# A change to a kernel

A Trainium2 kernel in raw Bass. Each change is traced through the code before it is run; then its result is given, and at the end why.

## The inputs

From the reference program:

~~~python
D_MODEL = 1024
BATCH = 1
SEQ = 512
DEPTH = 1
N_Q_HEADS = 8
N_KV_HEADS = 2
GROUP = N_Q_HEADS // N_KV_HEADS
HEAD_DIM = 64
ROT_DIM = HEAD_DIM // 4
ROPE_THETA = 500000.0
WINDOW = 128
ATTN_BLOCK = 128
ATTN_WIDTH = N_Q_HEADS * HEAD_DIM
KV_WIDTH = N_KV_HEADS * HEAD_DIM
HGRN_HEADS = 4
HGRN_KEY_DIM = 128
HGRN_VAL_DIM = 128
HGRN_KEY_WIDTH = HGRN_HEADS * HGRN_KEY_DIM
HGRN_WIDTH = HGRN_HEADS * HGRN_VAL_DIM
HGRN_CHUNK = 64
IN_SIZES = (ATTN_WIDTH, KV_WIDTH, KV_WIDTH,
            HGRN_KEY_WIDTH, HGRN_KEY_WIDTH, HGRN_WIDTH, HGRN_WIDTH,
            D_MODEL, D_MODEL)
IN_WIDTH = sum(IN_SIZES)
N_GROUPS = 4
EXPERTS_PER_GROUP = 8
N_EXPERTS = N_GROUPS * EXPERTS_PER_GROUP
TOP_K = 2
EXPERT_FF = 512
MOE_BLOCK = 128
NORM_EPS = 1e-6
CHUNK = 64
N_LEFT_CHUNKS = 8
BAND = (N_LEFT_CHUNKS + 1) * CHUNK
D_MIX = D_MODEL
D_ATTN = D_MIX // 2
N_HEADS = D_ATTN // HEAD_DIM
D_POOL = D_MIX - D_ATTN
POOL_WINDOWS = (2, 4, 8, 16)
N_POOL_GROUPS = len(POOL_WINDOWS)
def setup_inputs(seed=0):
    out = dict(first_inputs(seed))
    for name, value in second_inputs(seed + 1).items():
        if name != "x":
            out[name + "_2"] = value
    return out
def setup_inputs(seed=0):
    import zlib
    import numpy as np
    out = dict(_drawn_inputs(seed))
    spreads = {}
    factors = {'q_norm_w': 4.597,
     'k_norm_w': 7.335,
     'attn_sinks': 63.709,
     'hgrn_norm_w': 2.784,
     'b_router_group': 3.224,
     'q_norm_2': 7.971,
     'k_norm_2': 7.968}
    for name, (base, spread) in spreads.items():
        noise = np.random.default_rng([zlib.crc32(name.encode()), seed]).standard_normal(out[name].shape)
        drawn = base * np.exp(spread * noise) if base else spread * noise
        out[name] = __import__('jax').numpy.asarray(drawn.astype(out[name].dtype))
    for name, factor in factors.items():
        out[name] = (out[name] * factor).astype(out[name].dtype)
    return out
~~~

## The kernel

This version passes the check below. Parts that the changes do not touch are left out, as marked.

~~~python
from contextlib import ExitStack
import concourse.bass as bass
from concourse import mybir
ALU = mybir.AluOpType
ACT = mybir.ActivationFunctionType
AX = mybir.AxisListType
F32 = mybir.dt.float32
F32R = mybir.dt.float32r
I32 = mybir.dt.int32
U32 = mybir.dt.uint32
T, D, NB = 512, 1024, 4
EPS = 1e-6
# ... lines 13 to 26 left out
class Eng:
    def __init__(self, sem):
        self.sem, self.n, self.seen, self.items = sem, 0, {}, []
    def op(self, fn, *deps, inc=True):
# ... lines 31 to 33 left out
        self.items.append(("op", waits, fn, (self.sem, 1) if inc else None))
        return (self.sem, self.n) if inc else None
    def dma(self, fn, slot, *deps):
        waits = self.waits(deps)
        slot[1] += 16
        self.items.append(("op", waits, fn, (slot[0], 16)))
# ... lines 40 to 63 left out
        self.at = 0
        self.lo, self.hi = 0, 8
    def span(self, lo, hi):
        self.lo, self.hi, self.at = lo, hi, lo
    def take(self, n=1):
        for _ in range(16):
            b = self.at
            if b % n == 0 and b + n <= self.hi and not any(self.held[b:b + n]):
                break
            self.at = self.at + 1 if self.at + 1 < self.hi else self.lo
        else:
            raise ValueError("no bank is free")
        self.at = b + n if b + n < self.hi else self.lo
        return self.hold(b, n)
    def hold(self, b, n=1):
        for i in range(b, b + n):
            assert not self.held[i]
            self.held[i] = True
        return b, [self.free[b + i] for i in range(n)]
    def give(self, b, tok, n=1):
        for i in range(n):
            self.free[b + i] = tok
            self.held[b + i] = False
# ... lines 87 to 127 left out
    def take(self, key):
        u = self.taken
        assert self.plan[u][0] == key, (self.plan[u][0], key)
        self.split_to(u + self.nh)
        self.taken += 1
        _, _, kc, n = self.plan[u]
        h = self.hi[u % self.nh][:, 0:kc * n].rearrange("p (k n) -> p k n", k=kc)
        l = self.lo[u % self.nh][:, 0:kc * n].rearrange("p (k n) -> p k n", k=kc)
        return u, h, l, self.sp[u]
# ... lines 137 to 176 left out
INP = [("qa", 0, 512), ("kv", 512, 768), ("qh", 768, 1280), ("fh", 1280, 1792), ("ih", 1792, 2304),
       ("gh", 2304, 2816), ("za0", 2816, 3328), ("za1", 3328, 3840), ("zb0", 3840, 4352), ("zb1", 4352, 4864)]
# ... lines 179 to 195 left out
def program(nc, I, out):
# ... lines 197 to 203 left out
    def at(name, off, shape, dt=F32):
        n = 4
        for s in shape[1:]:
            n *= s
        o = arena + int(off * KB)
        assert o % 32 == 0 and o + n <= end, (name, off, n, end - arena)
        return nc.alloc_sbuf_tensor_at(name, shape, dt, offset=o)
    with ctx:
        def sem(name):
            return ctx.enter_context(nc.semaphore(name))
        def slot(name):
            return [sem(name), 0]
        PS = ctx.enter_context(nc.psum_tensor("PS", [128, 8, 512], F32))
# ... lines 217 to 224 left out
        x_sb = at("x_sb", 0, [128, NB, D])
        C1 = at("C1", 16, [128, NC1])
        SM = at("SM", 19.25, [128, 176])
# ... lines 228 to 231 left out
        n1c, n2c, f1c, mxc, f2c = (SM[:, 8 * i:8 * i + 8] for i in range(5))
# ... lines 233 to 237 left out
        ss4, ms4, sd4, rs4 = (SM[:, 92 + 4 * i:96 + 4 * i] for i in range(4))
# ... lines 239 to 241 left out
        wt = SM[:, 132:140]
# ... lines 243 to 246 left out
        s_pe, s_act, s_dve, s_pool, s_sp = (sem("s_" + n) for n in ("pe", "act", "dve", "pool", "sp"))
        g.pe, g.act, g.dve, g.pool, g.sp = Eng(s_pe), Eng(s_act), Eng(s_dve), Eng(s_pool), Eng(s_sp)
        g.banks = Banks()
        engs = ("pe", "act", "dve", "pool", "sp")
        wslots = [slot(f"s_w{i}") for i in range(4)]
# ... lines 252 to 258 stand in the diff
        pool = lambda *a, **k: g.pool.op(*a, **k)
        def mm(o, l, r, st, sp, *deps, inc=False):
            return pe(lambda e: e.matmul(o, l, r, start=st, stop=sp), *deps, inc=inc)
        def tr(o, i, *deps, inc=False):
            return pe(lambda e: e.transpose(o, i, ident), *deps, inc=inc)
        def tt(o, a, b, op, *deps, on=dve):
            return on(lambda e: e.tensor_tensor(o, a, b, op), *deps)
        def ts(o, a, s1, s2, op0, op1, *deps, on=dve):
            if op1 is None:
                return on(lambda e: e.tensor_scalar(o, a, s1, None, op0), *deps)
            return on(lambda e: e.tensor_scalar(o, a, s1, s2, op0, op1), *deps)
        def stt(o, a, s, b, op0, op1, *deps):
            return dve(lambda e: e.scalar_tensor_tensor(out=o, in0=a, scalar=s, in1=b, op0=op0, op1=op1), *deps)
        def af(o, i, f, *deps, scale=1.0, bias=0.0, acc=None):
            if acc is not None:
                return act(lambda e: e.activation(o, i, f, bias=bias, scale=scale, accum_out=acc), *deps)
            return act(lambda e: e.activation(o, i, f, bias=bias, scale=scale), *deps)
        def red(o, i, op, *deps):
            return dve(lambda e: e.tensor_reduce(o, i, AX.X, op), *deps)
        def cp(o, i, *deps):
            return dve(lambda e: e.tensor_copy(o, i), *deps)
        def acp(o, i, *deps):
            return act(lambda e: e.copy(o, i), *deps)
        def rcp(o, i, *deps):
            return dve(lambda e: e.reciprocal(o, i), *deps)
        def bc(a, axis, shape):
            return a.unsqueeze(axis).broadcast_to(shape)
        def hilo(h, l, src, *deps):
            a = acp(h, src, *deps)
            b = tt(l, src, h.bitcast(F32), ALU.subtract, a, *deps)
            return [a, b]
# ... lines 290 to 292 left out
        HNW = at("HNW", 30.5, [128, 128])
        POS = at("POS", 31, [128, 4], I32)
# ... lines 295 to 304 stand in the diff
        cdma(M1[:, :], I["c_m1"])
        cdma(MK[:, :], I["c_mask"])
# ... lines 307 to 331 stand in the diff
            for ui in range(nu):
                u, h, l, tok = st.take(key)
                kc = h.shape[1]
                for i in range(nbk):
                    n = h.shape[2] if orient == "a" else 512
                    fr = g.banks.hold(i)[1] if ui == 0 else None
                    o = PS[:, i, 0:n]
                    for kk in range(kc):
                        k = k0 + kk
                        s0 = ui == 0 and kk == 0
                        s1 = ui == nu - 1 and kk == kc - 1
                        dp = [tok, fr if s0 else None, xdeps[k]]
                        if orient == "a":
                            xa, xb = xh[:, k, i * 128:i * 128 + 128], xl[:, k, i * 128:i * 128 + 128]
                            mm(o, xa, h[:, kk, :], s0, False, dp)
                            mm(o, xa, l[:, kk, :], False, False)
                            t = mm(o, xb, h[:, kk, :], False, s1, inc=kk == kc - 1)
                        else:
                            wh, wl = h[:, kk, i * 128:i * 128 + 128], l[:, kk, i * 128:i * 128 + 128]
                            mm(o, wh, xh[:, k, :], s0, False, dp)
                            mm(o, wh, xl[:, k, :], False, False)
                            t = mm(o, wl, xh[:, k, :], False, s1, inc=kk == kc - 1)
                    if i == nbk - 1:
                        st.done(u, t)
                    if ui == nu - 1:
                        g.banks.give(i, evac(i, i, t))
                    g.last = t
                    yield
                k0 += kc
        def dense(*a):
            for _ in dense_steps(*a):
# ... lines 363 to 378 stand in the diff
        qT = at("qT", 108, [128, 4, T])
        kT = at("kT", 116, [128, 2, T])
# ... lines 381 to 383 left out
        attnT = at("attnT", 132, [128, 4, T])
# ... lines 385 to 387 left out
        ANG, KF, CS, SN = (at(n, 128 + 0.125 * i, [128, 4, 8]) for i, n in enumerate(("ANG", "KF", "CSt", "SNt")))
# ... lines 389 to 399 left out
        t2 = ts(CS[:, :, :], ANG[:, :, :], 1.5707963267948966, None, ALU.add, None, t)
        t2 = ts(KF[:, :, :], CS[:, :, :], 3.141592653589793, -6.283185307179586, ALU.is_gt, ALU.mult, t2)
        t2 = tt(CS[:, :, :], CS[:, :, :], KF[:, :, :], ALU.add, t2)
        t2 = ts(CS[:, :, :], CS[:, :, :], 3.1415925, -3.1415925, ALU.min, ALU.max, t2)
        t_rope = [af(SIN[:, :, :], SN[:, :, :], ACT.Sin, t), af(COS[:, :, :], CS[:, :, :], ACT.Sin, t2)]
        l0, l1 = lbr[:, 0:4], lbr[:, 4:8]
        lm, le0, le1, lsum, lb, oml = (lbs[:, 4 * i:4 * i + 4] for i in range(6))
# ... lines 407 to 414 left out
        t_lb = ts(oml, lb, -1.0, 1.0, ALU.mult, ALU.add, t)
# ... lines 416 to 431 left out
        t_at = []
        def attention():
            t_ss = []
            t_prev = [None, None]
            for i in range(NB):
                a = af(sq[:, i % 2, :], qkn[:, i, :, :].rearrange("p h d -> p (h d)"), ACT.Square, t_q, t_prev[i % 2])
                r = red(QS[:, i * 10:i * 10 + 10], sq[:, i % 2, :].rearrange("p (h d) -> p h d", h=10), ALU.add, a)
                t_prev[i % 2] = r
                t_ss.append(r)
# ... lines 441 to 452 stand in the diff
            sb_ = bc(SIN[:, :, :], 2, [128, 4, 10, 8])
            a1 = tt(R[0][:, :, :, :], x1, cb, ALU.mult, t_n, t_rope)
            a2 = tt(R[1][:, :, :, :], x2, sb_, ALU.mult, t_n, t_rope)
            a3 = tt(R[2][:, :, :, :], x2, cb, ALU.mult, t_n)
            a4 = tt(R[3][:, :, :, :], x1, sb_, ALU.mult, t_n)
# ... lines 458 to 469 stand in the diff
                    t = tr(PS[:, b, i * 128:i * 128 + 128], qkn[:, i, 2 * j:2 * j + 2, :].rearrange("p h d -> p (h d)"),
                           t_r, fr, inc=i == 3)
# ... lines 472 to 478 stand in the diff
                    t = tr(PS[:, b, i * 128:i * 128 + 128], kd[:, i, j, :], t_kd, fr, inc=i == 3)
# ... lines 480 to 486 stand in the diff
                n, j = it // 2, it % 2
                W = 256 if n else 128
                k0 = (n - 1) * 128 if n else 0
                s = sA[it % 2][:, :, 0:W]
                c = SS[:, 20 * (it % 2):20 * (it % 2) + 20]
                mx, es, l, nm = c[:, 0:4], c[:, 4:8], c[:, 8:12], c[:, 12:16]
                b, fr = g.banks.take(2)
                for par in range(2):
                    for jj in range(2):
                        pr = 2 * j + jj
# ... lines 497 to 510 left out
            def weights(st_):
                n, j, W, s, c, te = st_
                it = 2 * n + j
                t5 = tt(c[:, 8:12], c[:, 8:12], c[:, 4:8], ALU.add, te)
                t5 = rcp(c[:, 16:20], c[:, 8:12], t5)
                t6 = tt(s, s, bc(c[:, 16:20], 2, [128, 4, W]), ALU.mult, t5, te)
                ev = []
                for kb in range(W // 128):
                    b, fr = g.banks.take()
                    for hh in range(4):
                        t = tr(PS[:, b, hh * 128:hh * 128 + 128], s[:, hh, kb * 128:kb * 128 + 128], t6, fr, inc=hh == 3)
                    a = acp(pTb[it % 2][:, kb, :, :].rearrange("p h q -> p (h q)"), PS[:, b, :], t, t_pT[it % 2])
                    g.banks.give(b, a)
                    ev.append(a)
                t_sfree[it % 2] = ev
                return ev
            def values(st_, ev):
                n, j, W, s, c, te = st_
                it, nkb = 2 * n + j, W // 128
                b, fr = g.banks.take()
                for par in range(2):
                    for kb in range(nkb):
                        t = mm(PS[par * 64:par * 64 + 64, b, 0:256], vn[:, n - nkb + 1 + kb, j * 64:j * 64 + 64],
                               pTb[it % 2][:, kb, 2 * par:2 * par + 2, :].rearrange("p h q -> p (h q)"), kb == 0,
                               kb == nkb - 1, ev, t_v, fr, inc=kb == nkb - 1)
                t_pT[it % 2] = t
                a = acp(attnT[:, 2 * j:2 * j + 2, n * 128:n * 128 + 128],
# ... lines 538 to 553 stand in the diff
        def ev_qh(i, b, t):
# ... lines 555 to 579 stand in the diff
        def ev_z(i, b, t):
# ... lines 581 to 589 stand in the diff
            KE = [at("KE0", 104, [128, T]), at("KE1", 106, [128, T])]
            AT = [at("AT0", 108, [128, T]), at("AT1", 110, [128, T])]
            ho = at("ho", 112, [128, 4, NB, 128])
            St = at("St", 120, [128, 128])
            QB = at("QB", 120.5, [128, T])
            KN = at("KN", 122.5, [128, 3, 128])
            TK = nc.alloc_sbuf_tensor_at("TK", [128, T], F32, offset=spare)
            hss = at("hss", 31.5, [128, 16])
            eb = at("eb", 31.5625, [128, 4])
# ... lines 599 to 604 stand in the diff
                tk = af(E[h % 2][:, :], bb[:, h, :], ACT.Copy, t_fg[h], lns[h], t_attn, tE[h % 2], scale=-1.0, bias=1.0)
                t = dve(lambda e, h=h: e.tensor_tensor_scan(bb[:, h, :], M1[:, 256:768], kh[:, h, :], 0.0, ALU.mult, ALU.add),
                        lns[h], t_c, tk)
                tc_ = cp(kh[:, h, :], E[h % 2][:, :], tk, t)
# ... lines 609 to 615 stand in the diff
                nb = T // (2 * hw)
                bv = bb[:, h, :].rearrange("p (n w) -> p n w", w=2 * hw)
                t = tt(e_[:, :].rearrange("p (n w) -> p n w", w=2 * hw), bv,
# ... lines 619 to 637 stand in the diff
            def place(h, lv, b, t):
                av = AT[h % 2][:, :].rearrange("p (c t) -> p c t", c=4)
                a = dve(lambda e: e.copy_predicated(
                    av, bc(MK[:, lv * 128:lv * 128 + 128], 1, [128, 4, 128]),
                    PS[:, b, :].rearrange("p (c t) -> p c t", c=4)), t, tA[h % 2], t_c)
# ... lines 643 to 648 stand in the diff
                tb0 = [scans[h], kks[h]]
                t1 = af(QB[:, :], b3, ACT.Exp, tb0, s_free[0])
                bv = b3.rearrange("p (n w) -> p n w", w=128)
                t = tt(TK[:, :].rearrange("p (n w) -> p n w", w=128), bv, bv[:, :, 127:128].broadcast_to([128, 4, 128]),
# ... lines 653 to 732 stand in the diff
        WR = at("WR", 29, [128, 8, 36])
        BR = at("BR", 30.25, [128, 36])
        s_r = slot("s_r")
        g.pool.dma(lambda e: e.dma_start(n2b[:, :], I["norm2_w"].partition_broadcast(128)[:, 0, :]), s_r, g.hgrn_end,
                   t_attn, t_gs)
        g.pool.dma(lambda e: e.dma_start(WR[:, :, :], I["w_router"]), s_r)
        g.pool.dma(lambda e: e.dma_start(BR[:, :], I["b_router"].partition_broadcast(128)[:, 0, :]), s_r)
        t_r = (s_r[0], s_r[1])
        aTh, aTl = at("aTh", 96, [128, 4, T], F32R), at("aTl", 104, [128, 4, T], F32R)
        t_aT = []
        for c in range(4):
            t_aT.append(hilo(aTh[:, c, :], aTl[:, c, :], attnT[:, c, :], t_attn, g.hgrn_end))
        zr = [at(f"zr{i}", 112 + 2 * i, [128, 512]) for i in range(8)]
        mTh, mTl = at("mTh", 32, [128, 8, T], F32R), at("mTl", 48, [128, 8, T], F32R)
        s_zr = [slot(f"s_zr{i}") for i in range(8)]
        t_mT, t_zfree = [], [None] * 8
        for c in range(2):
            zl = []
            for i in range(4):
                for w in range(2):
# ... lines 753 to 758 stand in the diff
                return ta_[i]
            def ev_bh(i, b, t):
                z0, z1 = zr[2 * i][:, :], zr[2 * i + 1][:, :]
                a = tt(z1, z1, PS[:, b, :], ALU.mult, t, zl[2 * i + 1])
                s = tt(z0, z0, z1, ALU.add, a, ta_[i])
                x = hilo(mTh[:, 4 * c + i, :], mTl[:, 4 * c + i, :], z0, s, t_in_end)
                t_zfree[2 * i] = t_zfree[2 * i + 1] = x
                t_mT.append(x)
# ... lines 767 to 778 stand in the diff
            t_wo = dense(st, ("wo", c), 2, "a", mTh, mTl, t_mT, 4, ev_add(c))
        hn = at("hn", 32, [128, NB, D])
# ... lines 781 to 798 stand in the diff
                t = mm(PS[:, b, tb * 36:tb * 36 + 36], hnT[:, k, tb * 128:tb * 128 + 128], WR[:, k, :], k == 0, k == 7,
                       t_hT2, t_r, fr, inc=k == 7)
        t_lg = tt(Lg[:, :, :], PS[:, b, 0:144].rearrange("p (b n) -> p b n", b=4), bc(BR[:, :], 1, [128, 4, 36]), ALU.add, t, t_r)
        g.banks.give(b, t_lg)
        t_hs = []
        for tb in range(NB):
# ... lines 805 to 808 left out
        mst = Stream(g, wplan2, mslots, mraw, mhi, mlo, 0.25,
# ... lines 810 to 843 left out
        m2, o2, t2, to2 = first_max(l2, 8, t, dec8)
# ... lines 845 to 847 left out
        t3 = ts(den, e2, 1.0, None, ALU.add, None, t)
        t3 = rcp(den, den, t3)
        gwv = gw.rearrange("p (b k) -> p b k", k=2)
        t3 = tt(gwv[:, :, 0], gsum, den, ALU.mult, t3, t_pg)
# ... lines 852 to 858 left out
        b, fr = g.banks.take()
        for tb in range(NB):
# ... lines 861 to 888 left out
        t_rkm = ts(rkm, rkm, -1.0, None, ALU.add, None, t)
        S = [at(f"S{i}", 137.5 + 2 * i, [128, NB, 2, WIN], F32R) for i in range(2)]
# ... lines 891 to 895 left out
        HF = [at(f"HF{i}", 62 + i, [128, 256]) for i in range(2)]
        YT = [at(f"YT{i}", 109.5 + 4 * i, [128, D]) for i in range(2)]
        GT = [at(f"GT{i}", 32 + 4 * i, [128, D]) for i in range(4)]
        def experts(st, s_y, s_g, t0, t_rkm, t_idx):
# ... lines 900 to 1014 left out
            last = []
            gfree = [None] * 4
            n = 0
            xt = None
            for b in range(NB):
                for k in range(2):
                    j = 2 * b + k
                    gt = GT[n % 4]
                    t = g.pool.dma(lambda q, gt=gt, j=j: q.indirect_dma_start(
# ... lines 1024 to 1034 stand in the diff
            a = tt(rc1, rc1, rc2, ALU.mult, a, b_)
            w = tt(wt, gw, rc1, ALU.mult, a, t_gw)
            c = ts(rc2, rk, 0.0, float(WIN - 1), ALU.max, ALU.min, a)
            c = tt(rc2, rc2, ek, ALU.add, c)
            return [w, cp(SI[:, 0:8], rc2, c)]
# ... lines 1040 to 1046 stand in the diff
            s = sem(n)
            lsems.append(s)
            return s
        loop = tuple(Eng(lsem("l_" + n)) for n in engs)
        g.pe, g.act, g.dve, g.pool, g.sp = loop
        g.banks = Banks()
# ... lines 1053 to 1056 left out
        t_c = t_hs = t_gw = None
# ... lines 1058 to 1062 left out
        t_c, t_hs, t_gw = keep
# ... lines 1064 to 1066 left out
        g.pe, g.act, g.dve, g.pool, g.sp = main
        g.banks = main_banks
        st = Stream(g, wplan3, wslots, raw, hi, lo, 0.0, [mst.raw_end(i) for i in (2, 3, 4, 0)],
                    [mst.hl_end(0), mst.hl_end(1)])
        st.load_to(4)
# ... lines 1072 to 1086 stand in the diff
                    nb = (b0 - a0) // 128
                    tg_ = {}
                    def ev_g(i, b, t):
                        tg_[i] = af(sg[i][:, :], PS[:, b, :], ACT.Silu, t, t_sg[i], deps)
                        return tg_[i]
                    def ev_u(i, b, t):
# ... lines 1093 to 1095 left out
                        t_sg[i] = x
                        t_h[f] = x
                        return m
                    dense(st, (pre, "g", half, gi), 2, "b", xh, xl, t_xT, nb, ev_g)
                    dense(st, (pre, "u", half, gi), 2, "b", xh, xl, t_xT, nb, ev_u)
                for c in range(2):
# ... lines 1102 to 1115 stand in the diff
        s2 = at("s2", 128.5, [128, 4, T])
        P2 = [at(f"P2{i}", o, [128, 4, 128]) for i, o in enumerate((136.5, 138.5, 140.5, 90))]
        Bt = at("Bt", 32, [128, 8, 256])
        a2T = at("a2T", 40, [128, 4, T])
        QW = at("QW", 21, [128, 2, 64])
        QS2 = at("QS2", 21.5, [128, 64])
        PW = at("PW", 22, [128, 4, 128])
# ... lines 1123 to 1147 left out
        for w, (src, tk) in enumerate(((qn, t_q2), (kn, t_k2))):
# ... lines 1149 to 1158 left out
        for w, (src, dst, tk) in enumerate(((qn, q2T, t_q2), (kn, k2T, t_k2))):
# ... lines 1160 to 1198 left out
        t_at = []
        tsf = [t_qk, t_ss]
        tpT = None
        for qb in range(NB):
            W = (qb + 1) * 128
            Wn = min(W, 256)
            Wf = W - Wn
            for j in range(2):
# ... lines 1207 to 1236 left out
                for hh in range(4):
                    h = 4 * j + hh
                    o = PS[(h % 2) * 64:(h % 2) * 64 + 64, bo, (hh // 2) * 128:(hh // 2) * 128 + 128]
                    for kb in range(qb + 1):
                        t = mm(o, v2[:, kb, h * 64:h * 64 + 64], P2[kb][:, hh, :], kb == 0, kb == qb, ev, t_v2, fro,
                               inc=kb == qb)
                tpT = t
# ... lines 1244 to 1246 left out
                t_at.append(a)
        t_cat = [hilo(a2h[:, c, :], a2l[:, c, :], a2T[:, c, :], t_at, t_in2) for c in range(4)] + t_pool
        class Cat:
            def __init__(self, a, b):
                self.a, self.b = a, b
            def __getitem__(self, key):
# ... lines 1253 to 1275 stand in the diff
            for it in items:
                if it[0] == "op":
                    _, waits, fn, inc = it
# ... lines 1279 to 1281 left out
                    if inc:
                        ins.then_inc(*inc)
                elif it[0] == "wait":
                    for s, v in it[1]:
                        e.wait_ge(s, v)
                else:
                    _, waits, body, name = it
# ... lines 1289 to 1354 left out
    for lv in range(7):
# ... lines 1356 to 1389 left out
    I = {n: nc.dram_tensor("in_" + n, a.shape, mybir.dt.from_np(a.dtype), kind="ExternalInput").ap()
         for n, a in arrays.items()}
# ... lines 1392 to 1395 left out
~~~

## The check

Each version is built for the chip and then run in the instruction-level simulator with its race detector on. The run must end, and the outputs must be finite and agree with the reference within bounds. A version can fail by a data race, a semaphore race, a deadlock, NaN or inf, wrong values, a read of memory that it has not written, or a refusal by the build. The simulator fills memory that was never written with NaN and refuses most reads of bytes that still belong to an earlier tile.

## Change 1, to the kernel above

~~~diff
--- before.py
+++ after.py
@@ -252,7 +252,7 @@
         mslots = [slot(f"s_m{i}") for i in range(5)]
         s_const = slot("s_const")
         s_late = slot("s_late")
-        s_xin = slot("s_xin")
+        s_xin = [slot(f"s_xin{i}") for i in range(NB)]
         pe = lambda *a, **k: g.pe.op(*a, **k)
         act = lambda *a, **k: g.act.op(*a, **k)
         dve = lambda *a, **k: g.dve.op(*a, **k)
@@ -295,10 +295,12 @@
         def cdma(dst, src, s=None):
             return g.sp.dma(lambda e: e.dma_start(dst, src), s or s_const)
         for tb in range(NB):
-            cdma(x_sb[:, tb, :], I["x"][0, tb * 128:tb * 128 + 128, :], s_xin)
-        t_x = (s_xin[0], s_xin[1])
-        cdma(C1[:, :], I["c_f32"])
-        cdma(SM[:, 0:68], I["c_par"])
+            cdma(x_sb[:, tb, :], I["x"][0, tb * 128:tb * 128 + 128, :], s_xin[tb])
+        t_xin = [(q[0], q[1]) for q in s_xin]
+        s_first = slot("s_first")
+        cdma(C1[:, :], I["c_f32"], s_first)
+        cdma(SM[:, 0:68], I["c_par"], s_first)
+        t_c0 = (s_first[0], s_first[1])
         wplan, wplan2, wplan3 = make_plan(I)
         st = Stream(g, wplan, wslots[0:3], raw[0:3], hi, lo, 0.0)
         st.load_to(3)
@@ -307,25 +309,35 @@
         cdma(POS[:, :], I["positions"])
         cdma(WQK[:, :, :].rearrange("p h d -> p (h d)"), I["qk_norm"].partition_broadcast(128)[:, 0, :])
         cdma(HNW[:, :], I["hgrn_norm_w"].partition_broadcast(128)[:, 0, :])
-        t_c = (s_const[0], s_const[1])
-        def stats(xs, *deps):
-            a = [af(xs[:, tb, :], x_sb[:, tb, :], ACT.Square, *deps, acc=ss4[:, tb:tb + 1]) for tb in range(NB)]
-            b = ts(ms4, ss4, 1.0 / D, EPS, ALU.mult, ALU.add, a)
-            c = af(sd4, ms4, ACT.Sqrt, b)
-            return rcp(rs4, sd4, c), a
-        def norm_t(xs, wcol, th, tl, *deps):
-            r, a = stats(xs, *deps)
-            b = [ts(xs[:, tb, :], x_sb[:, tb, :], rs4[:, tb:tb + 1], None, ALU.mult, None, r, a) for tb in range(NB)]
+        t_c = [(s_const[0], s_const[1]), t_c0]
+        def norm_steps(xs, tx, *deps):
+            for tb in range(NB):
+                c = slice(tb, tb + 1)
+                a = af(xs[:, tb, :], x_sb[:, tb, :], ACT.Square, tx[tb], *deps, acc=ss4[:, c])
+                b = ts(ms4[:, c], ss4[:, c], 1.0 / D, EPS, ALU.mult, ALU.add, a)
+                b = af(sd4[:, c], ms4[:, c], ACT.Sqrt, b)
+                yield tb, [rcp(rs4[:, c], sd4[:, c], b), a]
+        def transposed(xs, toks, evac):
+            fr = {c: g.banks.hold(c)[1] for c in range(8)}
+            for tb in range(NB):
+                for c in range(8):
+                    t = tr(PS[:, c, tb * 128:tb * 128 + 128], xs[:, tb, c * 128:c * 128 + 128], toks[tb],
+                           fr[c] if tb == 0 else None, t_c0, inc=tb == 3)
+                    if tb == 3:
+                        fr[c] = t
+            for c in range(8):
+                g.banks.give(c, evac(c, fr[c]))
+        def norm_t(xs, wcol, th, tl, tx, *deps):
+            b = [ts(xs[:, tb, :], x_sb[:, tb, :], rs4[:, tb:tb + 1], None, ALU.mult, None, r)
+                 for tb, r in norm_steps(xs, tx, *deps)]
             toks = []
-            for c in range(8):
-                bk, fr = g.banks.take()
-                for tb in range(NB):
-                    t = tr(PS[:, bk, tb * 128:tb * 128 + 128], xs[:, tb, c * 128:c * 128 + 128], b, fr, t_c, inc=tb == 3)
-                h = af(th[:, c, :], PS[:, bk, :], ACT.Copy, t, t_c, *deps, scale=wcol[:, c:c + 1])
-                l = stt(tl[:, c, :], PS[:, bk, :], wcol[:, c:c + 1], th[:, c, :].bitcast(F32), ALU.mult, ALU.subtract,
+            def evac(c, t):
+                h = af(th[:, c, :], PS[:, c, :], ACT.Copy, t, t_c0, *deps, scale=wcol[:, c:c + 1])
+                l = stt(tl[:, c, :], PS[:, c, :], wcol[:, c:c + 1], th[:, c, :].bitcast(F32), ALU.mult, ALU.subtract,
                         h, *deps)
-                g.banks.give(bk, [h, l])
                 toks.append([h, l])
+                return [h, l]
+            transposed(xs, b, evac)
             return toks
         def dense_steps(st, key, nu, orient, xh, xl, xdeps, nbk, evac):
             k0 = 0
@@ -363,16 +375,15 @@
                 pass
             return g.last
         def interleave(main, side):
-            for _ in main:
-                next(side, None)
-            for _ in side:
-                pass
+            for n in side:
+                for _ in range(n):
+                    next(main, None)
         def chain(*gens):
             for ge in gens:
                 yield from ge
         xs = at("xs", 64, [128, NB, D])
         xTh, xTl = at("xTh", 32, [128, 8, T], F32R), at("xTl", 48, [128, 8, T], F32R)
-        t_xT = norm_t(xs, n1c, xTh, xTl, t_x)
+        t_xT = norm_t(xs, n1c, xTh, xTl, t_xin)
         t_xs_dead = t_xT
         qkn = at("qkn", 96, [128, NB, 10, 64])
         vn = at("vn", 106, [128, NB, 128])
@@ -441,12 +452,10 @@
             t = ts(QS[:, :], QS[:, :], 1.0 / 64, EPS, ALU.mult, ALU.add, t_ss)
             t = af(QS[:, :], QS[:, :], ACT.Sqrt, t)
             t = rcp(QS[:, :], QS[:, :], t)
-            yield
             t_n = []
             for i in range(NB):
                 a = tt(qkn[:, i, :, :], qkn[:, i, :, :], bc(QS[:, i * 10:i * 10 + 10], 2, [128, 10, 64]), ALU.mult, t, t_q)
                 t_n.append(tt(qkn[:, i, :, :], qkn[:, i, :, :], WQK[:, :, :], ALU.mult, a, t_c))
-            yield
             R = [at(f"R{i}", 120 + 1.25 * i, [128, 4, 10, 8]) for i in range(4)]
             x1, x2 = qkn[:, :, :, 0:8], qkn[:, :, :, 8:16]
             cb = bc(COS[:, :, :], 2, [128, 4, 10, 8])
@@ -458,12 +467,12 @@
             b1 = tt(x1, R[0][:, :, :, :], R[1][:, :, :, :], ALU.subtract, a1, a2, a4)
             b2 = tt(x2, R[2][:, :, :, :], R[3][:, :, :, :], ALU.add, a3, a4, a2)
             t_r = [b1, b2]
-            yield
             t_kd = []
             for i in range(NB):
                 for rep in range(2):
                     t_kd.append(cp(kd[:, i, :, rep * 64:rep * 64 + 64], qkn[:, i, 8:10, :], t_r))
             t_qT = []
+            yield 6
             for j in range(4):
                 b, fr = g.banks.take()
                 for i in range(NB):
@@ -472,7 +481,6 @@
                 a = acp(qT[:, j, :], PS[:, b, :], t)
                 g.banks.give(b, a)
                 t_qT.append(a)
-                yield
             for j in range(2):
                 b, fr = g.banks.take()
                 for i in range(NB):
@@ -480,7 +488,7 @@
                 a = acp(kT[:, j, :], PS[:, b, :], t, t_ss)
                 g.banks.give(b, a)
                 t_qT.append(a)
-            yield
+            yield 1
             t_sfree = [t_qT, t_qT]
             t_pT = [None, None]
             def scores(it):
@@ -538,16 +546,16 @@
                         PS[:, b, 0:256].rearrange("p (c q) -> p c q", c=2), t)
                 g.banks.give(b, a)
                 t_at.extend([a, t])
-            before = None
-            for it in range(9):
-                now = scores(it) if it < 8 else None
-                yield
-                if before:
-                    ev = weights(before)
-                    yield
-                    values(before, ev)
-                    yield
-                before = now
+            sc, ev = {}, {}
+            for it in range(10):
+                if it < 8:
+                    sc[it] = scores(it)
+                    yield 1
+                if 0 <= it - 1 < 8:
+                    ev[it - 1] = weights(sc[it - 1])
+                if it >= 2:
+                    values(sc[it - 2], ev[it - 2])
+                yield 1
         qh, bb = at("qh", 64, [128, 4, T]), at("bb", 72, [128, 4, T])
         kh, vh = at("kh", 80, [128, 4, T]), at("vh", 88, [128, NB, 512])
         t_qh, t_fg, t_vh = {}, {}, []
@@ -555,25 +563,16 @@
             t_qh[i] = af(qh[:, i, :], PS[:, b, :], ACT.Silu, t, t_xs_dead)
             return t_qh[i]
         def ev_fh(i, b, t):
-            a = af(bb[:, i, :], PS[:, b, :], ACT.Sigmoid, t, t_xs_dead)
-            t_fg[i] = ts(bb[:, i, :], bb[:, i, :], oml[:, i:i + 1], lb[:, i:i + 1], ALU.mult, ALU.add, a, t_lb)
-            return a
+            t_fg[i] = acp(bb[:, i, :], PS[:, b, :], t, t_xs_dead)
+            return t_fg[i]
         def ev_vh(i, b, t):
             t_vh.append(acp(vh[:, i, :], PS[:, b, :], t))
             return t_vh[-1]
         gs = at("gs", 124, [128, NB, 512])
         t_gs = []
         def ev_gh(i, b, t):
-            a = af(gs[:, i, :], PS[:, b, :], ACT.Silu, t, t_attn)
-            v = gs[:, i, :].rearrange("p (h v) -> p h v", h=4)
-            t_gs.append(tt(v, v, bc(HNW[:, :], 1, [128, 4, 128]), ALU.mult, a, t_c))
-            return a
-        g.banks.span(4, 8)
-        interleave(chain(dense_steps(st, "qh", 2, "b", xTh, xTl, t_xT, 4, ev_qh),
-                         dense_steps(st, "fh", 2, "b", xTh, xTl, t_xT, 4, ev_fh),
-                         dense_steps(st, "ih", 2, "a", xTh, xTl, t_xT, 4, ev_vh)), attention())
-        t_attn = list(t_at)
-        dense(st, "gh", 2, "a", xTh, xTl, t_xT, 4, ev_gh)
+            t_gs.append(acp(gs[:, i, :], PS[:, b, :], t, t_attn))
+            return t_gs[-1]
         s_z = [slot("s_z0"), slot("s_z1")]
         t_z = [None, None]
         zi = [0]
@@ -581,9 +580,15 @@
             c = zi[0]
             zi[0] += 1
             sg = stg[c % 2]
-            a = af(sg[:, :], PS[:, b, :], ACT.Sigmoid, t, t_z[c % 2])
+            a = acp(sg[:, :], PS[:, b, :], t, t_z[c % 2])
             t_z[c % 2] = g.act.dma(lambda e: e.dma_start(zsp[c, :, :], sg[:, :]), s_z[c % 2], a)
             return a
+        g.banks.span(4, 8)
+        evs = {"qh": ev_qh, "fh": ev_fh, "ih": ev_vh, "gh": ev_gh}
+        inproj = chain(*[dense_steps(st, n, 2, "a" if n in ("ih", "gh") else "b", xTh, xTl, t_xT, 4, evs.get(n, ev_z))
+                         for n, _, _ in INP[2:]])
+        interleave(inproj, attention())
+        t_attn = list(t_at)
         def hgrn():
             E = [at("E0", 96, [128, T]), at("E1", 98, [128, T])]
             QE = [at("QE0", 100, [128, T]), at("QE1", 102, [128, T])]
@@ -599,6 +604,9 @@
             z = [dve(lambda e, A=A: e.memset(A[:, :], 0.0), t_attn) for A in AT]
             t_ho = []
             tE, tQ, tK, tA = [None, None], [None, None], [None, None], [z[0], z[1]]
+            tsg = [af(bb[:, h, :], bb[:, h, :], ACT.Sigmoid, t_fg[h]) for h in range(4)]
+            for h in range(4):
+                t_fg[h] = ts(bb[:, h, :], bb[:, h, :], oml[:, h:h + 1], lb[:, h:h + 1], ALU.mult, ALU.add, tsg[h], t_lb)
             lns = [af(kh[:, h, :], bb[:, h, :], ACT.Ln, t_fg[h]) for h in range(4)]
             scans, kks = [], []
             for h in range(4):
@@ -609,7 +617,7 @@
                 tE[h % 2] = tc_
                 scans.append(t)
                 kks.append(tc_)
-            yield
+            yield 3
             def decay(h, lv, p):
                 e_ = E[p]
                 hw = 64 >> lv
@@ -619,19 +627,19 @@
                        bv[:, :, hw - 1:hw].broadcast_to([128, nb, 2 * hw]), ALU.subtract, scans[h], kks[h], tE[p])
                 t = af(e_[:, :], e_[:, :], ACT.Abs, t)
                 return af(e_[:, :], e_[:, :], ACT.Exp, t, scale=-1.0)
-            def products(h, lv, p, td):
+            def scaled(h, lv, p, td):
                 if lv == 7:
-                    qs, ks, tq, tk = qh[:, h, :], kh[:, h, :], [t_qh[h], kks[h]], None
-                else:
-                    q_, k_ = QE[p], KE[p]
-                    tq = tt(q_[:, :], qh[:, h, :], E[p][:, :], ALU.mult, td, t_qh[h], tQ[p])
-                    tk = tt(k_[:, :], kh[:, h, :], E[p][:, :], ALU.mult, td, kks[h], tK[p], on=pool)
-                    tE[p] = [tq, tk]
-                    qs, ks = q_[:, :], k_[:, :]
+                    return qh[:, h, :], kh[:, h, :], [t_qh[h], kks[h]]
+                q_, k_ = QE[p], KE[p]
+                tk = tt(k_[:, :], kh[:, h, :], E[p][:, :], ALU.mult, td, kks[h], tK[p], on=pool)
+                tq = tt(q_[:, :], qh[:, h, :], E[p][:, :], ALU.mult, td, t_qh[h], tQ[p])
+                tE[p] = [tq, tk]
+                return q_[:, :], k_[:, :], [tq, tk]
+            def products(h, lv, p, qs, ks, tq):
                 b, fr = g.banks.take()
                 for c in range(4):
                     t = mm(PS[:, b, c * 128:c * 128 + 128], ks[:, c * 128:c * 128 + 128], qs[:, c * 128:c * 128 + 128],
-                           True, True, tq, tk, fr, inc=c == 3)
+                           True, True, tq, fr, inc=c == 3)
                 if lv < 7:
                     tQ[p] = tK[p] = t
                 return b, t
@@ -643,6 +651,13 @@
                 g.banks.give(b, a)
                 tA[h % 2] = a
             s_free = [None, None, None, None]
+            hTh, hTl = at("hTh", 64, [128, 4, T], F32R), at("hTl", 72, [128, 4, T], F32R)
+            g.t_hT = []
+            def gates():
+                for i in range(NB):
+                    a = af(gs[:, i, :], gs[:, i, :], ACT.Silu, t_gs[i])
+                    v = gs[:, i, :].rearrange("p (h v) -> p h v", h=4)
+                    t_gs[i] = tt(v, v, bc(HNW[:, :], 1, [128, 4, 128]), ALU.mult, a, t_c, on=pool)
             def tail(h):
                 AH = AT[h % 2]
                 b3 = bb[:, h, :]
@@ -653,80 +668,83 @@
                        ALU.subtract, tb0, s_free[1])
                 t = af(TK[:, :], TK[:, :], ACT.Exp, t, scale=-1.0)
                 te = af(eb[:, :], bv[:, :, 127], ACT.Exp, tb0, s_free[3])
-                yield
                 t1 = tt(QB[:, :], QB[:, :], qh[:, h, :], ALU.mult, t1, on=pool)
                 t = tt(TK[:, :], TK[:, :], kh[:, h, :], ALU.mult, t, on=pool)
-                yield
+                yield 1
+                yield 1
                 b, fr = g.banks.take()
                 for c in range(3):
                     t2 = tr(PS[:, b, c * 128:c * 128 + 128], TK[:, c * 128:c * 128 + 128], t, fr, inc=c == 2)
                 a = acp(KN[:, :, :].rearrange("p c k -> p (c k)"), PS[:, b, 0:384], t2, s_free[2])
                 g.banks.give(b, a)
-                yield
+                yield 1
                 bo, fro = g.banks.take()
                 tS = s_free[3]
                 for c in range(4):
                     o = PS[:, bo, c * 128:c * 128 + 128]
                     v = vh[:, c, h * 128:h * 128 + 128]
+                    if c < 3:
+                        b, fr = g.banks.take()
+                        t3 = mm(PS[:, b, 0:128], KN[:, c, :], v, True, True, a, t_vh, fr, inc=True)
                     t = mm(o, AH[:, c * 128:c * 128 + 128], v, True, c == 0, tA[h % 2], t_vh, fro, inc=c == 0)
                     if c:
                         t = mm(o, QB[:, c * 128:c * 128 + 128], St[:, :], False, True, t1, tS, inc=True)
                     if c < 3:
-                        b, fr = g.banks.take()
-                        t3 = mm(PS[:, b, 0:128], KN[:, c, :], v, True, True, a, fr, inc=True)
                         if c == 0:
                             tS = cp(St[:, :], PS[:, b, 0:128], t3, tS, t)
                         else:
                             tS = stt(St[:, :], St[:, :], eb[:, c:c + 1], PS[:, b, 0:128], ALU.mult, ALU.add, t3, tS, te, t)
                         g.banks.give(b, tS)
-                    yield
+                    yield 1
                 tA[h % 2] = [t, tA[h % 2]]
                 hv = ho[:, h, :, :].rearrange("p c v -> p (c v)")
                 a = cp(hv, PS[:, bo, :], t)
                 g.banks.give(bo, a)
-                t4 = af(TK[:, :], hv, ACT.Square, a, t2)
-                t4 = red(hss[:, 4 * h:4 * h + 4], TK[:, :].rearrange("p (c v) -> p c v", c=4), ALU.add, t4)
+                t4 = tsq = af(TK[:, :], hv, ACT.Square, a, t2)
+                hs = hss[:, 4 * h:4 * h + 4]
+                t4 = red(hs, TK[:, :].rearrange("p (c v) -> p c v", c=4), ALU.add, t4)
                 s_free[0], s_free[1], s_free[2], s_free[3] = t, t4, t3, [tS, t]
-                t_ho.append([a, t4])
-                yield
-            todo = [(h, lv) for h in range(4) for lv in range(8)]
-            tails = []
-            td, pr = {}, {}
-            for i in range(len(todo) + 2):
-                if i < len(todo) and todo[i][1] < 7:
-                    td[i] = decay(*todo[i], i % 2)
-                if 0 <= i - 1 < len(todo):
-                    pr[i - 1] = products(*todo[i - 1], (i - 1) % 2, td.get(i - 1))
-                if i >= 2:
-                    place(*todo[i - 2], *pr[i - 2])
-                    if todo[i - 2][1] == 7:
-                        tails.append(tail(todo[i - 2][0]))
-                if tails and next(tails[0], 1) == 1:
-                    tails.pop(0)
-                yield
-            for q in tails:
-                for _ in q:
-                    yield
-            tQB, tKN = s_free[0], s_free[2]
-            t = ts(hss[:, :], hss[:, :], 1.0 / 128, EPS, ALU.mult, ALU.add, t_ho)
-            t = af(hss[:, :], hss[:, :], ACT.Sqrt, t)
-            t = rcp(hss[:, :], hss[:, :], t)
-            hTh, hTl = at("hTh", 64, [128, 4, T], F32R), at("hTl", 72, [128, 4, T], F32R)
-            g.t_hT = []
-            for h in range(4):
-                a = tt(ho[:, h, :, :], ho[:, h, :, :], bc(hss[:, 4 * h:4 * h + 4], 2, [128, NB, 128]), ALU.mult, t, t_ho)
-                a = tt(ho[:, h, :, :], ho[:, h, :, :], gs[:, :, h * 128:h * 128 + 128], ALU.mult, a, t_gs)
+                t4 = ts(hs, hs, 1.0 / 128, EPS, ALU.mult, ALU.add, t4)
+                t4 = af(hs, hs, ACT.Ln, t4)
+                t4 = af(hs, hs, ACT.Exp, t4, scale=-0.5)
+                a = tt(ho[:, h, :, :], ho[:, h, :, :], gs[:, :, h * 128:h * 128 + 128], ALU.mult, a, tsq, t_gs, on=pool)
+                a = tt(ho[:, h, :, :], ho[:, h, :, :], bc(hs, 2, [128, NB, 128]), ALU.mult, a, t4)
+                yield 1
+                yield 1
                 b, fr = g.banks.take()
                 for c in range(4):
                     t2 = tr(PS[:, b, c * 128:c * 128 + 128], ho[:, h, c, :], a, fr, inc=c == 3)
-                x = hilo(hTh[:, h, :], hTl[:, h, :], PS[:, b, :], t2, t_ho, scans, kks, tE, tQ, tK, tQB)
+                x = hilo(hTh[:, h, :], hTl[:, h, :], PS[:, b, :], t2, scans[h], kks[h], tE, tQ, tK, s_free)
                 g.banks.give(b, x)
                 g.t_hT.append(x)
-                yield
-            g.hgrn_end = [t_ho, g.t_hT, tE, tQ, tK, tKN, tQB, tA, s_free]
+                t_ho.append([a, t2])
+                yield 1
+            todo = [(h, lv) for h in range(4) for lv in range(8)]
+            tails = []
+            td, sc, pr = {}, {}, {}
+            for i in range(len(todo) + 3):
+                if 0 <= i - 1 < len(todo):
+                    sc[i - 1] = scaled(*todo[i - 1], (i - 1) % 2, td.get(i - 1))
+                if i < len(todo) and todo[i][1] < 7:
+                    td[i] = decay(*todo[i], i % 2)
+                if 0 <= i - 2 < len(todo):
+                    pr[i - 2] = products(*todo[i - 2], (i - 2) % 2, *sc[i - 2])
+                if i >= 3:
+                    place(*todo[i - 3], *pr[i - 3])
+                    if todo[i - 3][1] == 7:
+                        if not tails:
+                            gates()
+                        tails.append(tail(todo[i - 3][0]))
+                for q in list(tails):
+                    next(q, None)
+                yield 1
+            for q in tails:
+                yield from q
+            g.hgrn_end = [t_ho, g.t_hT, tE, tQ, tK, tA, s_free, t_gs]
             g.hTh, g.hTl = hTh, hTl
-        interleave(chain(*[dense_steps(st, n, 2, "b", xTh, xTl, t_xT, 4, ev_z) for n in ("za0", "za1", "zb0", "zb1")]),
-                   hgrn())
+        interleave(inproj, hgrn())
+        for _ in inproj:
+            pass
         t_in_end = (g.pe.sem, g.pe.n)
         g.banks.span(0, 8)
         n2b = at("n2b", 128, [128, D])
@@ -753,6 +771,7 @@
                     q = 2 * i + w
                     zl.append(g.pool.dma(lambda e, q=q, w=w, i=i, c=c: e.dma_start(zr[q][:, :], zsp[8 * w + 4 * c + i, :, :]),
                                        s_zr[q], t_z, g.hgrn_end, t_zfree[q]))
+            zl = [af(zr[q][:, :], zr[q][:, :], ACT.Sigmoid, zl[q]) for q in range(8)]
             ta_ = {}
             def ev_ba(i, b, t):
                 ta_[i] = tt(zr[2 * i][:, :], zr[2 * i][:, :], PS[:, b, :], ALU.mult, t, zl[2 * i])
@@ -767,12 +786,12 @@
                 return a
             dense(st, ("ba", c), 1, "b", aTh, aTl, t_aT, 4, ev_ba)
             dense(st, ("bh", c), 1, "b", g.hTh, g.hTl, g.t_hT, 4, ev_bh)
-        t_x2 = []
+        t_x2 = [None] * NB
         def ev_add(c):
             def f(i, b, t):
                 v = x_sb[:, i, c * 512:c * 512 + 512]
                 a = tt(v, v, PS[:, b, :], ALU.add, t)
-                t_x2.append(a)
+                t_x2[i] = a
                 return a
             return f
         for c in range(2):
@@ -781,18 +800,14 @@
         hnT = at("hnT", 48, [128, 8, T])
         hnh, hnl = at("hnh", 64, [128, NB, D], F32R), at("hnl", 80, [128, NB, D], F32R)
         Lg = at("Lg", 102, [128, 4, 36])
-        moe_free = [t_wo, g.t_hT, t_aT, t_mT, t_x2, g.hgrn_end]
-        r, a = stats(hn, moe_free)
-        t_hn = [stt(hn[:, tb, :], x_sb[:, tb, :], rs4[:, tb:tb + 1], n2b[:, :], ALU.mult, ALU.mult, r, a, t_r)
-                for tb in range(NB)]
+        moe_free = [t_wo, g.t_hT, t_aT, t_mT, g.hgrn_end]
+        t_hn = [stt(hn[:, tb, :], x_sb[:, tb, :], rs4[:, tb:tb + 1], n2b[:, :], ALU.mult, ALU.mult, r, t_r)
+                for tb, r in norm_steps(hn, t_x2, moe_free)]
         t_hT2 = []
-        for c in range(8):
-            b, fr = g.banks.take()
-            for tb in range(NB):
-                t = tr(PS[:, b, tb * 128:tb * 128 + 128], hn[:, tb, c * 128:c * 128 + 128], t_hn, fr, inc=tb == 3)
-            a = acp(hnT[:, c, :], PS[:, b, :], t, moe_free)
-            g.banks.give(b, a)
-            t_hT2.append(a)
+        def ev_hnT(c, t):
+            t_hT2.append((cp if c % 2 else acp)(hnT[:, c, :], PS[:, c, :], t, moe_free))
+            return t_hT2[-1]
+        transposed(hn, t_hn, ev_hnT)
         b, fr = g.banks.take()
         for tb in range(NB):
             for k in range(8):
@@ -1024,11 +1039,11 @@
                         gt[:, :], None, ysp[:, :], bass.IndirectOffsetOnAxis(ap=SI[:, j:j + 1], axis=0)),
                         s_g[n % 4], tY, tXG, t_idx, gfree[n % 4], t0)
                     v = x_sb[:, b, :]
-                    xt = stt(v, gt[:, :], wt[:, j:j + 1], v, ALU.mult, ALU.add, t, t_idx, last[-1:])
+                    xt = stt(v, gt[:, :], wt[:, j:j + 1], v, ALU.mult, ALU.add, t, t_idx, last[-1:] if k else None)
                     gfree[n % 4] = xt
                     last.append(xt)
                     n += 1
-            return last
+            return [last[2 * b + 1] for b in range(NB)], last
         def index(*deps):
             a = ts(rc1, rk, 0.0, None, ALU.is_ge, None, *deps)
             b_ = ts(rc2, rk, float(WIN), None, ALU.is_lt, None, *deps)
@@ -1040,7 +1055,7 @@
         s_y = [slot(f"s_y{i}") for i in range(2)]
         s_g = [slot(f"s_g{i}") for i in range(4)]
         t_idx = index(*t_e)
-        t_moe = experts(mst, s_y, s_g, [t_lg, t_hs, t_hT2, t_hn], t_rkm, t_idx)
+        t_moe, t_gth = experts(mst, s_y, s_g, [t_lg, t_hs, t_hT2, t_hn], t_rkm, t_idx)
         main, main_banks = (g.pe, g.act, g.dve, g.pool, g.sp), g.banks
         lsems = []
         def lsem(n):
@@ -1072,15 +1087,15 @@
         s_small = [mst.raw_end(1), t_lg, t_r]
         s_b = slot("s_b")
         FNB = at("FNB", 128, [128, D])
-        def ffn(pre, wcol, scale_half, deps):
+        def ffn(pre, wcol, tx, deps):
             xs = at("xs_" + pre, 32, [128, NB, D])
             xh, xl = at("xh_" + pre, 48, [128, 8, T], F32R), at("xl_" + pre, 64, [128, 8, T], F32R)
             th, tl = at("th_" + pre, 80, [128, 11, T], F32R), at("tl_" + pre, 102, [128, 11, T], F32R)
             sg = [at(f"sg{i}_" + pre, 124 + 2 * i, [128, 512]) for i in range(4)]
-            t_xT = norm_t(xs, wcol, xh, xl, deps)
+            t_xT = norm_t(xs, wcol, xh, xl, tx, deps)
             t_sg = [None] * 4
             t_dn = None
-            xt = []
+            xt = [None] * NB
             for half in range(2):
                 t_h = {}
                 for gi, (a0, b0) in enumerate(FCUTS):
@@ -1102,14 +1117,14 @@
                     def ev_d(i, b, t):
                         v = x_sb[:, i, c * 512:c * 512 + 512]
                         a = stt(v, PS[:, b, :], 0.5, v, ALU.mult, ALU.add, t)
-                        xt.append(a)
+                        xt[i] = a
                         return a
                     t_dn = dense(st, (pre, "d", half, c), 3, "a", th, tl, t_h, 4, ev_d)
-            return [xt, t_dn, t_sg]
-        t_f1 = ffn("ffn1", f1c, 0.5, [t_moe, t_rkm, t_idx])
+            return xt, [t_dn, t_sg]
+        t_x4, t_f1 = ffn("ffn1", f1c, t_moe, [t_gth, t_rkm, t_idx])
         xs = at("xs2", 32, [128, NB, D])
         xh, xl = at("xh2", 48, [128, 8, T], F32R), at("xl2", 64, [128, 8, T], F32R)
-        t_xT = norm_t(xs, mxc, xh, xl, t_f1)
+        t_xT = norm_t(xs, mxc, xh, xl, t_x4, t_f1)
         qn, kn, v2 = (at(n, 80 + 8 * i, [128, NB, 512]) for i, n in enumerate(("qn2", "kn2", "v2")))
         up = at("up", 104, [128, 4, 16 + T])
         q2T, k2T = at("q2T", 112.5, [128, 4, T]), at("k2T", 120.5, [128, 4, T])
@@ -1253,23 +1268,22 @@
                 k = key[1]
                 src, k = (self.a, k) if k < 4 else (self.b, k - 4)
                 return src[:, k, key[2]]
-        t_x3 = []
+        t_x3 = [None] * NB
         def ev_add2(c):
             def f(i, b, t):
                 v = x_sb[:, i, c * 512:c * 512 + 512]
                 a = tt(v, v, PS[:, b, :], ALU.add, t)
-                t_x3.append(a)
+                t_x3[i] = a
                 return a
             return f
         for c in range(2):
             t_wo = dense(st, ("wo2", c), 2, "a", Cat(a2h, pTh), Cat(a2l, pTl), t_cat, 4, ev_add2(c))
-        t_f2 = ffn("ffn2", f2c, 0.5, [t_x3, t_wo, t_at, tpT, t_cat, tsf])
+        t_x5, t_f2 = ffn("ffn2", f2c, t_x3, [t_wo, t_at, tpT, t_cat, tsf])
         t_fn = g.sp.dma(lambda e: e.dma_start(FNB[:, :], I["final_norm_2"].partition_broadcast(128)[:, 0, :]), s_late, t_f2)
         ot = at("ot", 32, [128, NB, D])
-        r, a = stats(ot, t_f2)
         s_o = slot("s_o")
-        for tb in range(NB):
-            t = stt(ot[:, tb, :], x_sb[:, tb, :], rs4[:, tb:tb + 1], FNB[:, :], ALU.mult, ALU.mult, r, a, t_fn)
+        for tb, r in norm_steps(ot, t_x5, t_f2):
+            t = stt(ot[:, tb, :], x_sb[:, tb, :], rs4[:, tb:tb + 1], FNB[:, :], ALU.mult, ALU.mult, r, t_fn)
             t = g.sp.dma(lambda e, tb=tb: e.dma_start(out[0, tb * 128:tb * 128 + 128, :], ot[:, tb, :]), s_o, t)
         g.sp.items.append(("wait", [t, (s_y[0][0], s_y[0][1]), (s_y[1][0], s_y[1][1]), (s_z[0][0], s_z[0][1]), (s_z[1][0], s_z[1][1])]))
         def play(e, items):
~~~

### Trace

1. Hunks in order.
- `s_xin` becomes four slots, and `C1` and `SM[:,0:68]` move to `s_first` with token `t_c0`. `t_c` becomes a list.
- `stats` becomes the generator `norm_steps` on one column per block of ss4, ms4, sd4 and rs4. `transposed` holds banks 0..7.
- `interleave` is driven by the side's yielded counts. Attention yields fewer times, and its loop runs scores(it), weights(it-1), values(it-2).
- `ev_fh`, `ev_gh` and `ev_z` become copies, with sigmoid and silu later. One `inproj` chain spans attention and hgrn.
- hgrn gets `scaled`, `gates`, overlapping tails, and a per-head norm and transpose.
- Sigmoid moves onto `zr`. `t_x2`, `xt`, `t_x3` and `t_moe` become per-block tokens. The gather chain loosens, ffn returns two values, and the final norm goes through `norm_steps` block by block.

2. Loads. Each x block has its own semaphore, waited at 16. `s_first` takes two DMAs and is waited only at 32, so one DMA's partial counts cannot satisfy it; the Trainium skill's DMA page says only the full count means landed. The first norm waits `t_c0` where it waited all constants. It reads `wcol`, which is SM columns 0..7 and inside `SM[:,0:68]`, and `ident`, whose definition is left out. The printed lines do not contradict it lying in C1.

3. norm_steps. For tb=0: Square writes xs[:,0] and ss4[0] after tx[0], then ts, Sqrt and rcp follow, each waiting on the previous. It yields `[rcp, a]`, and the scaling that overwrites xs[:,0] waits on both. tb=3 is identical on column 3. Is a block read before its last residual add? `t_x2[i]` is overwritten at c=1, and the c=0 add for the same i is an earlier count of the same DVE semaphore. The same holds for `xt[i]` over two halves and for `t_x3[i]`.

4. transposed. At tb=0, bank c waits `fr[c]`, and at tb=3 the increment token replaces it. Could an evacuation collide with PE in the same bank? evac(c) waits the tb=3 token of c, and PE does not write c again until `give` hands on the evacuation token. `norm_t`'s DVE read follows its ACT read through h. The four transposes in one bank use disjoint columns and nothing accumulates. All eight banks must be unheld: dense gives 0..3 at ui=1, and each printed `take` has its `give`.

5. How far does inproj run inside attention? Yields are 6, 1, then 8 times two and 2 times one, so 6+1+18=25. qh, fh and ih take 8 steps each, which is 24. Step 25 is gh ui=0 i=0, which evacuates nothing. Is `t_attn` needed before its assignment? `ev_gh` first runs at step 29, in the second interleave, after `t_attn = list(t_at)`. t_qh, t_fg and t_vh are complete by step 24, before hgrn uses them.

6. Attention rotation. At it=4: scores(4) reuses sA[0] and waits t_sfree[0] from weights(2), issued at it=3. weights(3) writes pTb[1] and waits t_pT[1], set by values(1) at it=3. values(2) then reads pTb[0]. At it=9 only values(7) runs, after weights(7) at it=8. The scores body is left out, but its order against weights two back is as before.

7. hgrn levels. At i=5: scaled(4) writes QE[0] and KE[0] after tQ[0] and tK[0] from products(2), issued at i=4. decay(5) writes E[1] after tE[1] from scaled(3). products(3) reads parity 1 with [tq, tk]. place(2) gives its bank. Level 7 reads qh and kh directly with t_qh and kks. The pool operands are all SBUF, so legal.

8. Tails. Tail h starts at i=8h+10 and takes ten segments: two for setup, one for KN, four for c, one for the epilogue up to yield 8, one empty, one with the final transposes. Do two tails clash? Tail h sets s_free in segment 8, at i=8h+17, and tail h+1 starts at 8h+18. TK is released by the reduction token, QB by the last matmul, KN by t3 of c=2, and St and eb by [tS, t]. The overlapped last segments read ho and write hTh and hTl through a bank of their own. AT[h%2] is rewritten by place for h+2 at i=8h+19, after tA was extended at 8h+17.

9. Chunk loop. c=0: the state product goes to b, AH@v goes to bo with stop and an increment, then cp into St waits t3 and t. c=1: AH@v starts in bo, QB@St stops it, and stt into St waits t, which is that read. c=3 has no state product. The t3 matmul sits in another bank, so no open group loses its bits. Banks 4..7: at most two product banks plus bo, or one product bank plus bo plus b, so three of four.

10. gates runs at i=10, when inproj is at 25+3+10=38 steps. gh ended at 32, so t_gs has four entries. Silu is followed by the pool multiply, and tails pick up the replaced tokens. ho is multiplied on pool after `tsq` has read it, then on DVE after `t4`. Ln of (mean+eps), then Exp with scale -0.5, gives the inverse root.

11. hTh[:,h,:] and hTl[:,h,:] lie over qh[:,h,:] and bb[:,h,:]. Are later heads hurt? Only head h's 2 KiB slices are written, at i=8h+19 for early heads, after all its products, QB and TK. t2, scans[h], kks[h] and s_free cover those readers. For h=3 the loop ends at i=34 after segment 1 and `yield from` completes it. Tail 2 completes its tenth segment first.

12. Later overlaps. n2b lies over gs (124..132). hgrn_end holds t_ho, whose DVE token follows the pool reads of gs. zr lies over ho, and t2 in t_ho covers the transposes. mTh lies over xTh and waits t_in_end, taken after inproj is exhausted.

13. z path. The copy is spilled raw, one DMA per stg slot in flight, and `zr` gets Sigmoid once after load. zl order is q=2i+w. At c=1 the reload waits t_zfree. `ev_z` needs no new guard, as ACT's `ev_gh` waits on t_attn precede it.

14. Gather. k=0 drops the wait on the other block's add; x_sb[:,b,:] was last touched on DVE before t_hn, which the gather carries through t0. k=1 waits k=0. t_moe takes last[1], [3], [5] and [7], and t_gth keeps all eight for buffer reuse. The loop's own call of `experts` is left out, so whether it uses the return value cannot be checked.

15. ffn returns xt and [t_dn, t_sg]. ot at 32 waits t_f2. The output DMAs share s_o, waited only at the final 64, and each waits its own stt.

16. Forecast. No printed line opens a fault. The riskiest new access is the early hTh/hTl write over qh and bb while other heads run, closed by the per-head slice and `hilo(..., t2, ..., scans[h], kks[h], tE, tQ, tK, s_free)`. What remains is the unseen `ident` placement and the unseen loop call. A pass is expected.

Verdict before the run: it passes the check (chance of passing: 82 in 100).

### Result

The version passed the check.

## Why change 1 passed

A near version failed with a data race:

~~~text
PsumBankConflict: PSUM bank conflict (core 0): Activation READ(PS) and the earlier DVE READ(PS) both use PSUM bank 6, partitions 0-31, and nothing orders them: the earlier instruction is DVE instruction #218 and engine Activation is only synchronized with DVE instructions through #216.
Prior Instruction I-5853 : DVE TensorCopy wait:S[s_pe]>=143 out=[dt.float32@ho_114_set:[[2048, 128], [1, 512]]] in=[dt.float32@PS_set+3072:[[4096, 128], [1, 512]]]  update:S[s_dve]++1
Current Instruction I-2518 : ACT Activation out=[dt.float32@TK_118_set:[[512, 128], [1, 512]]] in=[dt.float32@PS_set+3072:[[4096, 128], [1, 512]], 0, 1, 0] func=ActivationFunctionType.Square  update:S[s_act]++1
~~~

From that version to this one:

~~~diff
--- before.py
+++ after.py
@@ -700,6 +700,6 @@
                 hv = ho[:, h, :, :].rearrange("p c v -> p (c v)")
                 a = cp(hv, PS[:, bo, :], t)
-                t4 = af(TK[:, :], PS[:, bo, :], ACT.Square, t, t2)
-                g.banks.give(bo, [a, t4])
+                g.banks.give(bo, a)
+                t4 = tsq = af(TK[:, :], hv, ACT.Square, a, t2)
                 hs = hss[:, 4 * h:4 * h + 4]
                 t4 = red(hs, TK[:, :].rearrange("p (c v) -> p c v", c=4), ALU.add, t4)
@@ -708,5 +708,5 @@
                 t4 = af(hs, hs, ACT.Ln, t4)
                 t4 = af(hs, hs, ACT.Exp, t4, scale=-0.5)
-                a = tt(ho[:, h, :, :], ho[:, h, :, :], gs[:, :, h * 128:h * 128 + 128], ALU.mult, a, t_gs, on=pool)
+                a = tt(ho[:, h, :, :], ho[:, h, :, :], gs[:, :, h * 128:h * 128 + 128], ALU.mult, a, tsq, t_gs, on=pool)
                 a = tt(ho[:, h, :, :], ho[:, h, :, :], bc(hs, 2, [128, NB, 128]), ALU.mult, a, t4)
                 yield 1
~~~

The place that could most easily break is the tail's epilogue, where the finished bank `bo` is evacuated and squared. Here `a = cp(hv, PS[:, bo, :], t)` is the only reader of that bank. ACT then takes `hv`, the SBUF copy, in `t4 = tsq = af(TK[:, :], hv, ACT.Square, a, t2)` and waits for `a`. So `g.banks.give(bo, a)` is a complete release. Because ACT now reads `ho`, the pool multiply that overwrites `ho` must wait for `tsq`, and it does.

The near version squared `PS[:, bo, :]` with only `t, t2`. Both readers then waited for the last matmul and neither for the other. The message shows that pair: a DVE TensorCopy into `ho_114_set` and an ACT Square into `TK_118_set`, both at `PS_set+3072`, which is 6 × 512 words, bank 6. ACT was synchronized with DVE only through #216, and the copy is #218. Its `give(bo, [a, t4])` guarded the next owner of the bank, not the two readers from each other.

The deciding rule is in the message and in the Trainium skill's PSUM page: two engines may not be in one bank and quadrant at once, two reads included. The kernel before the change squared `hv` after `a` as well. The chip was not run.

The trace in hindsight. The forecast was right. Step 10 came nearest: it noted that the pool multiply follows `tsq`. No step asked who reads bank `bo` in the epilogue. Step 4 asked the collision question for the norm's banks, and step 9 followed the chunk loop and counted the banks held, without reaching the epilogue's reads of `bo`, so the trace did not check the access that failed in the near version.

One detail of step 4 is false as a general statement: `dense` gives a bank at `ui == nu - 1`. That is `ui=1` for the two-unit calls, but `ui=2` for the three-unit down projection that precedes the norm after `ffn1`. Its conclusion stands, because the banks are given before that norm either way. The other counts recompute: 25 steps in attention, `ev_gh` first at 29, gates at 38, ten tail segments.

Steps 2, 6, 13 and 14 lean on left-out lines: `ident`, the scores body, where `stg` lies, and the loop's call of `experts`. The pass settles these doubts for the simulator only.

To carry over. When a change to a PSUM evacuation adds or moves a second reader on another engine, check that one reader waits for the other's token. A release that lists both tokens orders only the bank's next owner. If the second reader takes the SBUF copy instead, check that whatever overwrites the copy waits for it.
